# Two-layer encoder: attention mixers and gated convolutional feed-forward blocks

A Trainium2 kernel in Tile, and a series of changes to it. Each change is traced through the code, then its result is given.

The kernel runs two layers, each a mixer followed by `ffn`, on 256 rows of width 2048. Weight blocks are loaded into raw tiles, in `home_unit` partly into `home`, and they or their sums are split by ScalarE and VectorE into a high and a low float32r part. TensorE then multiplies each 128-row slice by each operand block in three matmuls that accumulate in PSUM. Some block products use seven sub-products, whose sums are folded afterwards, in place of eight. The residual lives in tiles of tags `h0` and `h1`, one slot each; `put_away` moves it to DRAM, so the feed-forward up loop can use those slots for other tiles. Generators in `pending` and `beside` interleave the side work with the matmuls, and Tile orders every access and gives out the slots.

## The inputs

The reference program's inputs, by name, type and shape:

~~~text
x: float32 [1, 256, 2048]
a_w_qkv: float32 [1, 2048, 3072]
a_w_o: float32 [1, 2048, 2048]
a_q_gain: float32 [1, 128]
a_k_gain: float32 [1, 128]
b_w_qkv: float32 [1, 2048, 9216]
b_w_o: float32 [1, 3072, 2048]
rel_bias: float32 [32, 24]
mix_norm: float32 [2, 2048]
ffn_norm: float32 [2, 2048]
w_up: float32 [2, 2048, 11264]
conv_w: float32 [2, 3, 11264]
conv_b: float32 [2, 11264]
w_down: float32 [2, 5632, 2048]
final_norm: float32 [2048]
~~~

## The kernel

This version passes the check below. Parts that the changes do not touch are left out, as marked.

~~~python
from contextlib import ExitStack
from functools import partial
import concourse.bass as bass
import concourse.tile as tile
from concourse import mybir
from concourse._compat import with_exitstack
F32 = mybir.dt.float32
F32R = mybir.dt.float32r
AF = mybir.ActivationFunctionType
ALU = mybir.AluOpType
AX = mybir.AxisListType
P = 128
D = 2048
NT = 256
NKT = D // P
EPS = 1e-6
NPAIR = 11
NROW = 32 * NPAIR
HALVES = ((0, 6), (6, 11))
SCALE = 128.0 ** -0.5
NRAW, NHL = 4, 4
AHEAD = 60
UP = 1, 2, 4, 6, 8
MIX = (0, 1), (0, 2), (1, 1), (1, 2)
MIX_ORDER = (1, 0), (2, 0), (3, 0), (1, 1), (2, 1), (0, None), (3, 1)
EVEN = range(0, 16, 2)
UP_ORDER = (1, 0), (2, 0), (3, 0), (0, None), (1, 1), (2, 1), (3, 1)
NWARM = 11
QC = [(q, c) for q in range(4) for c in range(4)]
BY_POOL, BY_ACT, BY_DVE = QC[:7], QC[7:13], QC[13:]
@with_exitstack
def tile_encoder(ctx: ExitStack, tc: tile.TileContext, x, xT, w_a, w_ao, q_gain, k_gain, w_b, w_bo,
                 rel_bias, gains, w_up, conv, w_down, final_norm, rope, ident_c, onehot, out):
    nc = tc.nc
    PS = bass.MemoryType.PSUM
    cpool = ctx.enter_context(tc.tile_pool(name="cpool", bufs=1))
    hpool = ctx.enter_context(tc.tile_pool(name="hpool", bufs=1))
    spool = ctx.enter_context(tc.tile_pool(name="spool", bufs=1))
    small = ctx.enter_context(tc.tile_pool(name="small", bufs=2))
    accp = ctx.enter_context(tc.tile_pool(name="accp", bufs=4, space=PS))
    psp = ctx.enter_context(tc.tile_pool(name="psp", bufs=4, space=PS))
    dpool = ctx.enter_context(tc.tile_pool(name="dpool", bufs=1, space=bass.MemoryType.DRAM))
    ident = cpool.tile([P, P], F32, name="ident")
    gain = cpool.tile([P, 4, NKT], F32, name="gain")
    nhalf = cpool.tile([P, 8], F32, name="nhalf")
    act0 = cpool.tile([P, 8], F32, name="act0")
    nc.gpsimd.memset(nhalf, -0.5)
    nc.scalar.dma_start(gain, gains)
    nc.scalar.activation(act0, nhalf, AF.Copy)
    nc.gpsimd.dma_start(ident, ident_c)
    h = {}
    small.tile([P, 8], F32, name="space", bufs=1)
    uid = [0]
    def nm(s):
        uid[0] += 1
        return f"{s}_{uid[0]}"
    def h_cols(c0, c1):
        i = c0 // 1024
        if i not in h:
            h[i] = hpool.tile([P, 2, 1024], F32, tag=f"h{i}", name=nm("h"))
        return h[i][:, :, c0 % 1024:(c1 - 1) % 1024 + 1]
    def h_of(n):
        return h_cols(n * 512, (n + 1) * 512)
    away = [dpool.tile([P, 2, 1024], F32, name=f"away{i}") for i in range(2)]
    more, splits = [False], [0]
    def put_away(i):
        nc.gpsimd.dma_start(away[i], h.pop(i))
    def fetch(i):
        nc.gpsimd.dma_start(h_cols(1024 * i, 1024 * i + 1024), away[i])
    def new_split():
        splits[0] += 1
        if more[0] and splits[0] % 5 == 0:
            t = hpool.tile([P, 4, 512], F32R, tag="h1", name=nm("w"))
            return t[:, :2], t[:, 2:]
        return [spool.tile([P, 2, 512], F32R, tag=t, name=nm(t), bufs=NHL) for t in ("wh", "wl")]
    def ps_tile():
        return psp.tile([P, 512], F32, tag="ps", name=nm("ps"))
    turn = [0]
    def copy(o, i):
        turn[0] ^= 1
        if turn[0]:
            nc.scalar.activation(o, i, AF.Copy)
        else:
            nc.vector.tensor_copy(o, i)
    pending, spare, beside = [], [], []
    def start(gen):
        if next(gen, StopIteration) is not StopIteration:
            pending.append(gen)
    def step(mid=False):
        if mid:
            beside[:] = [g for g in beside if next(g, StopIteration) is not StopIteration]
            return
        while pending:
            if next(pending[0], StopIteration) is not StopIteration:
                return
            pending.pop(0)
        if spare and next(spare[0], StopIteration) is StopIteration:
            spare.pop(0)
    def drain(keep=0):
        while len(pending) > keep or beside:
            step(True)
            if len(pending) > keep:
                step()
    extra, count = [None], [0]
    def raw_tile():
        count[0] += 1
        if extra[0] and count[0] % 3 == 0:
            pool, tags = extra[0]
            tags.append(tags.pop(0))
            return pool.tile([P, 2, 512], F32, tag=tags[0], name=nm("raw"), bufs=2 if len(tags) == 1 else 1)
        return spool.tile([P, 2, 512], F32, tag="raw", name=nm("raw"), bufs=NRAW)
    newest, evac = [None], [None]
    def of_m(x, m):
        return x[m] if isinstance(x, tuple) else x[:, m * P:(m + 1) * P]
    def feed(accs, lhs, kg, wap, first, last, by_m=False, pieces=1, mid=None, begun=()):
        raws, w = [], 2048 // pieces
        for i in range(max(pieces, 2)):
            if pieces < 4 or i % 2 == 0:
                raws.append(raw_tile())
            w = min(w, 1024)
            r = raws[-1].rearrange("p a c -> p (a c)")
            k = i % 2 if pieces == 4 else 0
            nc.sync.dma_start(r[:, k * w:(k + 1) * w], wap[:, i * w:(i + 1) * w])
            if mid is not None:
                mid(i)
        def mms(order):
            for m, kt in order:
                (wh, wl), j = hls[kt // 2], kt % 2
                xh, xl = lhs[4 * kg + kt][:2]
                st, sp = first and kt == 0 and m not in begun, last and kt == 3
                xh, xl = of_m(xh, m), of_m(xl, m)
                nc.tensor.matmul(accs[m], xh, wh[:, j, :], start=st, stop=False)
                nc.tensor.matmul(accs[m], xh, wl[:, j, :], start=False, stop=False)
                nc.tensor.matmul(accs[m], xl, wh[:, j, :], start=False, stop=sp)
        hls = []
        for s in range(2):
            wh, wl = new_split()
            r = raws[s]
            with tc.high_priority(offset=AHEAD):
                for i in range(max(pieces // 2, 1)):
                    c = slice(i, i + 1) if pieces == 4 else slice(0, 2)
                    nc.scalar.activation(wh[:, c], r[:, c], AF.Copy)
                    newest[0] = nc.vector.tensor_tensor(wl[:, c], r[:, c], wh[:, c].bitcast(F32), ALU.subtract)
            hls.append((wh, wl))
            if not by_m:
                for kt in (2 * s, 2 * s + 1):
                    mms([(m, kt) for m in range(2)])
                    step(kt % 2 == 0)
        if by_m:
            mms([(m, kt) for m in range(2) for kt in range(4)])
    def new_acc():
        return [accp.tile([P, 512], F32, tag="acc", name=nm("acc")) for _ in range(2)]
    def project(w, n, lhs, kgs, by_m=False):
        accs = new_acc()
        for i, kg in enumerate(kgs):
            end = i == len(kgs) - 1
            feed(accs, lhs, kg, w[n, kg], i == 0, end, by_m and end)
        return accs
    def fast_unit(acc, pick, wap0, wap1, begun, end, spot):
        def load(wap, i):
            r = raw_tile()
            nc.sync.dma_start(r.rearrange("p a c -> p (a c)"), wap[:, i * 1024:(i + 1) * 1024])
            return r
        b11, b21, b22, b12 = load(wap0, 0), load(wap0, 1), load(wap1, 1), load(wap1, 0)
        t1, t2, t4 = (b11, b22, b21) if spot is None else (spot(i) for i in range(3))
        sums = {3: (t1, b11, b12), 5: (b12, b12, b22), 7: (t2, t1, b22), 6: (t4, t2, b21)}
        for i, (q, r) in enumerate(((1, b11), (2, b21), (3, b22), (5, t1), (7, b12), (6, t2), (4, t4))):
            wh, wl = new_split()
            with tc.high_priority(offset=AHEAD):
                if q in sums:
                    nc.vector.tensor_tensor(*sums[q], ALU.add)
                nc.scalar.activation(wh, r, AF.Copy)
                newest[0] = nc.vector.tensor_tensor(wl, r, wh.bitcast(F32), ALU.subtract)
            xh, xl = pick[q]
            for j in range(2):
                st = q not in begun and j == 0
                sp = q in end and j == 1
                a, b = (x[j] if isinstance(x, tuple) else x[:, j] for x in (xh, xl))
                nc.tensor.matmul(acc[q], a, wh[:, j], start=st, stop=False)
                nc.tensor.matmul(acc[q], a, wl[:, j], start=False, stop=False)
                nc.tensor.matmul(acc[q], b, wh[:, j], start=False, stop=sp)
            begun.add(q)
            if spot is not None:
                step(i % 2 == 0)
    def home_unit(acc, pick, wap0, wap1, begun, home):
        def flat(x):
            return x.rearrange("p a c -> p (a c)")
        def product(q, r, end=()):
            wh, wl = new_split()
            with tc.high_priority(offset=AHEAD):
                nc.scalar.activation(wh, r, AF.Copy)
                newest[0] = nc.vector.tensor_tensor(wl, r, wh.bitcast(F32), ALU.subtract)
            xh, xl = pick[q]
            for j in range(2):
                st, sp = q not in begun and j == 0, q in end and j == 1
                a, b = (x[j] if isinstance(x, tuple) else x[:, j] for x in (xh, xl))
                nc.tensor.matmul(acc[q], a, wh[:, j], start=st, stop=False)
                nc.tensor.matmul(acc[q], a, wl[:, j], start=False, stop=False)
                nc.tensor.matmul(acc[q], b, wh[:, j], start=False, stop=sp)
            begun.add(q)
        def total(o, x, y):
            with tc.high_priority(offset=AHEAD):
                nc.vector.tensor_tensor(o, x, y, ALU.add)
        t1, b12 = home[:, :2], home[:, 2:]
        nc.sync.dma_start(flat(t1), wap0[:, :1024])
        nc.sync.dma_start(flat(b12), wap1[:, :1024])
        nc.gpsimd.dma_start(flat(b12), wap1[:, 1024:], accum_op=ALU.add)
        product(1, t1, (1,))
        nc.gpsimd.dma_start(flat(t1), wap1[:, :1024], accum_op=ALU.add)
        def rest(end):
            b21, b22 = raw_tile(), raw_tile()
            nc.sync.dma_start(flat(b21), wap0[:, 1024:])
            nc.sync.dma_start(flat(b22), wap1[:, 1024:])
            product(2, b21, end)
            product(3, b22, end)
            total(b22, t1, b22)
            product(5, t1, end)
            product(7, b12, end)
            total(b21, b22, b21)
            product(6, b22, end)
            product(4, b21, end)
        return rest
    def fold(acc, n0, n1, one, two):
        def hs(m, n):
            return h_of(n)[:, m]
        tt = nc.vector.tensor_tensor
        a, v, w, c = one[:, 0], one[:, 1], two[:, 0], two[:, 1]
        nc.scalar.activation(a, acc[1], AF.Copy)
        yield
        tt(v, acc[6], a, ALU.subtract)
        tt(w, acc[7], v, ALU.add)
        yield
        tt(c, acc[5], v, ALU.add)
        tt(v, acc[5], w, ALU.add)
        yield
        tt(hs(0, n0), hs(0, n0), a, ALU.add)
        tt(hs(1, n0), hs(1, n0), w, ALU.subtract)
        yield
        tt(hs(0, n1), hs(0, n1), c, ALU.add)
        tt(hs(1, n1), hs(1, n1), v, ALU.add)
    def fold_away(acc, side, one, two):
        tt = nc.vector.tensor_tensor
        a, w, c, v = one[:, 0], one[:, 1], two[:, 0], two[:, 1]
        if side == 0:
            nc.scalar.activation(a, acc[1], AF.Copy)
            tt(v, acc[6], a, ALU.subtract)
            tt(w, acc[7], v, ALU.add)
            tt(c, acc[5], v, ALU.add)
            tt(v, acc[5], w, ALU.add)
            tt(a, acc[2], a, ALU.add)
            tt(w, acc[4], w, ALU.subtract)
        else:
            tt(c, acc[3], c, ALU.add)
            tt(v, acc[8], v, ALU.add)
    def pair(wd, ns, lhs, order, spot, folds, post, hurry=0, ready=None):
        (a2, a4), (a3, a8) = new_acc(), new_acc()
        acc, begun = {2: a2, 3: a3, 4: a4, 8: a8}, set()
        sides = [a2, a4], [a3, a8]
        fasts = [kg for kg, side in order if side is None]
        added, done = [], []
        def finish(side):
            added.append(side)
            if post is not None:
                return add_residual(sides[side], ns[side])
            if side == 0:
                done[:] = folds()
            fold_away(acc, side, *done)
            c = ns[side] * 512
            nc.gpsimd.dma_start(away[c // 1024][:, :, c % 1024:c % 1024 + 512], done[side], accum_op=ALU.add)
        def closing():
            yield from fold(acc, *ns, *folds())
            for side in range(2 if post else 0):
                yield
                while side not in added:
                    yield
                post(ns[side])
        for i, (kg, side) in enumerate(order):
            while ready is not None and kg not in ready:
                step()
            if i == 1 and post is not None and 1 not in h:
                fetch(1)
            if side is None:
                if kg == fasts[0]:
                    while beside:
                        step(True)
                    while ready is not None and "u" not in ready:
                        step()
                    acc.update({q: ps_tile() for q in (1, 5, 6, 7)})
                later = {s for _, s in order[i + 1:]}
                end = [q for q, s in ((1, None), (5, None), (6, None), (7, None), (2, 0), (4, 0), (3, 1))
                       if not later & {None, s}]
                fast_unit(acc, lhs[-1 - kg], wd[ns[0], kg], wd[ns[1], kg], begun, end, spot)
                if kg == fasts[-1]:
                    if post is not None:
                        beside.append(closing())
                    if 0 not in later:
                        finish(0)
                continue
            mine = ((2, 4), (3, 8))[side]
            end = not any(s in (side, None) for _, s in order[i + 1:])
            feed(sides[side], lhs, kg, wd[ns[side], kg], not begun.issuperset(mine), end,
                 begun=[m for m in range(2) if mine[m] in begun])
            begun.update(mine)
            for _ in range(hurry):
                if pending:
                    step()
            if end:
                finish(side)
    def project_last(w, n, lhs, kgs, first_done, last_done):
# ... lines 310 to 313 left out
        for kg in kgs[-2:]:
            hls = []
            for i in range(2):
                raw = raw_tile()
                wh, wl = (spool.tile([P, 2, 512], F32R, tag=t, name=nm(t), bufs=NHL) for t in ("wh", "wl"))
# ... lines 319 to 341 left out
        last_done(accs[1], parts)
    def project2(w, n0, n1, lhs, kgs, late, first_done, hook=None, cuts=(), drained=()):
        a0, a1 = new_acc(), new_acc()
        cuts = (0, *cuts, len(kgs) - late, len(kgs))
        for c0, c1 in zip(cuts, cuts[1:]):
            part, end = range(c0, c1), c1 == len(kgs)
            if end:
                drain()
                for gen in drained:
                    start(gen())
            for accs, n in ((a0, n0), (a1, n1)):
                for i in part:
                    kg = kgs[i]
                    mid = hook and hook(n == n0, kg)
                    feed(accs, lhs, kg, w[n, kg], i == 0, i == len(kgs) - 1,
                         pieces=4 if hook and i < 2 else 2 if hook else 1, mid=mid)
                if end and n == n0:
                    first_done(a0)
        return a1
    def split_in_order(hi, lo, src):
        tc.keep_in_program_order(nc.scalar.activation(hi, src, AF.Copy))
        tc.keep_in_program_order(nc.vector.tensor_tensor(lo, src, hi.bitcast(F32), ALU.subtract))
    def split(hi, lo, src):
        if lo is None:
            copy(hi, src)
            return
        nc.scalar.activation(hi, src, AF.Copy)
        nc.vector.tensor_tensor(lo, src, hi.bitcast(F32), ALU.subtract)
    def split_scaled(hi, lo, src, sc):
        nc.scalar.activation(hi, src, AF.Copy, scale=sc)
        if lo is None:
            return
        nc.vector.scalar_tensor_tensor(lo, src, sc, hi.bitcast(F32), ALU.mult, ALU.subtract)
# ... lines 375 to 382 left out
    def pair_tile(pool, shape, tag, bufs=1, whole=False):
        if whole:
            return pool.tile(shape, F32, tag=tag + "h", name=nm(tag), bufs=bufs), None
        return tuple(pool.tile(shape, F32R, tag=tag + c, name=nm(tag + c), bufs=bufs) for c in "hl")
    def new_hT(kt):
        t = hpool.tile([P, 2 * NT], F32R, tag=f"x{kt}", name=nm("xh"))
        return t[:, :NT], t[:, NT:], t
    def pair_slot(kt, shape, dt=F32, name="pr"):
        return hpool.tile(shape, dt, tag=f"a{kt // 2}", name=nm(name))
    def new_slots(kts):
# ... lines 393 to 397 left out
        return slots
    def sumsq_cols(ss, n, junk):
        for m in range(2):
            nc.scalar.activation(junk(), h_of(n)[:, m], AF.Square,
                                 accum_out=ss[:, m, n:n + 1])
    def quad_tile(pool, tag, bufs=1):
        return pool.tile([P, 4, 8, 32], F32, tag=tag, name=nm("quad"), bufs=bufs)
    def wide_tile(pool, tag, bufs=1):
        return pool.tile([P, 8, P], F32, tag=tag, name=nm("wide"), bufs=bufs)
    def quad_T(quad, at, src):
        nc.vector.transpose(quad[:, :, at, :], src.rearrange("p (x c t) -> p c x t", c=4, t=32))
    def quad_move(o, quad, qcs=QC):
        for q, c in qcs:
            nc.gpsimd.tensor_copy(o[32 * c:32 * c + 32, :, 32 * q:32 * q + 32],
                                  quad[32 * q:32 * q + 32, c])
    def block_T(o, s, b, g):
        rows, cols = slice(32 * g, 32 * g + 32), slice(32 * b, 32 * b + 32)
        nc.vector.transpose(o[cols].rearrange("p a (m t) -> p a m t", m=2)[:, :, :, rows],
                            s[rows].rearrange("p m (a c) -> p a m c", c=P)[:, :, :, cols])
    next_space = [None]
    def quad_place(o, quad, which, pool):
        for i in which:
# ... lines 420 to 423 left out
            else:
                nc.scalar.activation(dst, src, AF.Copy)
    def late_transpose(hT, n, g, pool, tag, new_quad):
        def put(kt, src):
            hT[kt] = new_hT(kt)
            split_scaled(*hT[kt][:2], src, gain[:, g, kt:kt + 1])
# ... lines 430 to 462 left out
    def rsqrt_mean(dst, ss, n, eps=EPS):
        w = ss.shape[-1]
        ms = small.tile([P, w], F32, tag="ms", name=nm("ms"))
        nc.vector.tensor_scalar(ms, ss, 1.0 / n, eps, op0=ALU.mult, op1=ALU.add)
        nc.gpsimd.tensor_tensor(dst, ms, nhalf[:, :w], ALU.pow)
    warm = spool.tile([P, 2, 512], F32R, tag="wl", name="warm", bufs=NHL)
# ... lines 469 to 472 left out
    def finish_rstd(ss):
        tot = small.tile([P, 2], F32, tag="tot", name=nm("tot"))
        nc.vector.tensor_reduce(tot, ss, axis=AX.X, op=ALU.add)
        rstd = small.tile([P, 2], F32, tag="rstd", name=nm("rstd"))
        rsqrt_mean(rstd, tot, D)
        return rstd
    def add_residual(accs, n):
        for m in range(2):
            hs = h_of(n)[:, m]
            nc.vector.tensor_tensor(hs, accs[m], hs, ALU.add)
    def new_ss():
        return small.tile([P, 2, 4], F32, tag="ss", name=nm("ss"))
    def junk_of(pool):
        return lambda: pool.tile([P, 512], F32, tag="junk", name=nm("junk"))
    def load_taps(l):
        cr = spool.tile([P, 3, P], F32, tag="cr", name=nm("cr"), bufs=1)
        cw = spool.tile([P, NROW], F32, tag="cw", name=nm("cw"), bufs=1)
# ... lines 490 to 500 left out
    def evac_scaled(pool, accs, rstd, bufs=2):
        o = pool.tile([P, 2, 512], F32, tag="stg", name=nm("stg"), bufs=bufs)
        for m in range(2):
            evac[0] = nc.scalar.activation(o[:, m, :], accs[m], AF.Copy, scale=rstd[:, m:m + 1])
        return o
    def sums_begun(lhs, kg, r, st, wait=0):
        for _ in range(wait):
            yield
        for j in range(4):
            hi, lo = lhs[4 * kg + j][:2]
            with tc.issue_after(newest[0].ins):
                nc.vector.tensor_tensor(r[:, j], hi.bitcast(F32), lo.bitcast(F32), ALU.add)
            if j == 1:
                yield
        v = r.rearrange("p (b j) (m t) -> p b j m t", b=2, m=2)
        st = st.rearrange("p i (j t) -> p i j t", j=2)
        a11, a21, a12, a22 = v[:, 0, :, 0], v[:, 0, :, 1], v[:, 1, :, 0], v[:, 1, :, 1]
        yield
        for o, x, y in ((0, a21, a22), (2, a21, a11), (1, a11, st[:, 0]), (3, a12, st[:, 1])):
            nc.vector.tensor_tensor(st[:, o], x, y, ALU.subtract)
        yield
    def sums_made(lhs, kg, at, st, picks):
        own = [pair_slot(at + 2 * i, [P, 4, 2, P], F32R, "s") for i in range(2)]
        split_in_order(*own, st.rearrange("p i (j t) -> p i j t", j=2))
        pick = {q: tuple(tuple(lhs[4 * kg + b + j][i][:, m * P:(m + 1) * P] for j in range(2)) for i in range(2))
                for q, b, m in ((1, 0, 0), (2, 2, 0), (4, 2, 1))}
        for q, i in ((5, 0), (6, 1), (7, 2), (3, 3)):
            pick[q] = own[0][:, i], own[1][:, i]
        picks[kg] = pick
    def sums(lhs, kg, at, r, st, picks):
        yield from sums_begun(lhs, kg, r, st)
        sums_made(lhs, kg, at, st, picks)
    def up_pair(w, ns, lhs, order, picks, junk, fold_tile, first_done, home=None):
        (a2, a4), (a3, a8) = new_acc(), new_acc()
        acc, begun = {2: a2, 3: a3, 4: a4, 8: a8}, set()
        if home is not None:
            acc[1] = ps_tile()
            rest = home_unit(acc, picks[0], w[ns[0], 0], w[ns[1], 0], begun, home)
        sides = (a2, a4), (a3, a8)
        tt = nc.vector.tensor_tensor
        for i, (kg, side) in enumerate(order):
            later = {s for _, s in order[i + 1:]}
            if side is None:
                acc.update({q: ps_tile() for q in (1, 5, 6, 7) if q not in acc})
                end = [q for q, s in ((1, None), (5, None), (6, None), (7, None), (2, 0), (4, 0), (3, 1))
                       if not later & {None, s}]
                if home is not None:
                    rest(end)
                else:
                    fast_unit(acc, picks[kg], w[ns[0], kg], w[ns[1], kg], begun, end, None)
            else:
                mine = ((2, 4), (3, 8))[side]
                feed(sides[side], lhs, kg, w[ns[side], kg], not begun.issuperset(mine),
                     not later & {side, None}, begun=[m for m in range(2) if mine[m] in begun])
                begun.update(mine)
            if 0 in begun or not begun >= {1, 2} or later & {0, None}:
                continue
            begun.add(0)
            a, t = junk(), fold_tile()
            v, w_ = t[:, 0], t[:, 1]
            nc.scalar.activation(a, acc[1], AF.Copy)
            with tc.issue_after(newest[0].ins):
                tt(v, acc[6], a, ALU.subtract)
                tt(w_, acc[7], v, ALU.add)
                tt(a2, a2, a, ALU.add)
                tt(a4, a4, w_, ALU.subtract)
            first_done((a2, a4))
            tt(v, acc[5], v, ALU.add)
            tt(w_, acc[5], w_, ALU.add)
        tt(a3, a3, v, ALU.add)
        tt(a8, a8, w_, ALU.add)
        return a3, a8
    def ffn(l, hT, ss_in, cw, g_next, last, side=None):
        with tc.tile_pool(name=nm("fpool"), bufs=1) as fp:
            junk = junk_of(fp)
            next_space[0] = fp, ("quad", 2), ("cv", 1)
            quad_tile(fp, "quad", 2)
            wide_tile(fp, "cv")
            fp.tile([P, 6, 2, P], F32R, tag="sx", name=nm("sx"), bufs=2)
# ... lines 580 to 582 left out
            part = small.tile([P, 2], F32, tag="part", name=nm("part"), bufs=1)
            hTn, ss = {}, new_ss()
            fins = []
            def fin(c0, c1):
                return fins[c0 // 512][:, c0 % 512:(c1 - 1) % 512 + 1]
            def load_fin():
                for n in range(4):
                    fins.append(hpool.tile([P, 512], F32, tag=f"x{n}", name=nm("fin")))
                    nc.gpsimd.dma_start(fins[n], final_norm[n * 512:(n + 1) * 512].partition_broadcast(P))
            def tap(n, j, i):
                k = 16 * n + 4 * (0, 2, 1, 3)[i] + j
                return cw[:, k:k + 1]
            def u_tile(i):
                return fp.tile([P, 4 * 2 * 129], F32, tag=f"u{i}", name=nm("u"))
            us = []
            def spot(i):
                return u_tile(i)[:, :1024].rearrange("p (a c) -> p a c", a=2)
            def folds():
                return [fp.tile([P, 2, 512], F32, tag=t, name=nm("fold")) for t in ("stg", "st")]
            def st_tile():
                return fp.tile([P, 2, 512], F32, tag="st", name=nm("fold"))
            def new_us():
                us[:] = [u_tile(i).rearrange("p (j m t) -> p j m t", j=4, m=2) for i in range(3)]
                for u in us:
                    nc.gpsimd.memset(u[:, :, 0, P:], 0.0)
            def halves(v):
                return v.rearrange("p (m t) -> p m t", m=2)
            def conv(blk):
# ... lines 611 to 617 left out
                for j in range(4):
# ... lines 619 to 622 left out
                    if j == 1:
                        yield
            def turned(s, u, at_once=False):
                quad = quad_tile(fp, "quad", 2)
                for m in range(2):
                    quad_T(quad, slice(m, 8, 2), s[:, m])
                def move(i, put):
                    q, c = QC[i]
                    put(u[32 * c:32 * c + 32, :, :, 32 * q:32 * q + 32],
                        quad[32 * q:32 * q + 32, c].rearrange("p (j m) t -> p j m t", m=2))
# ... lines 633 to 638 left out
            def gate_gen(accs, blk, value):
# ... lines 640 to 642 left out
                if value is not None:
# ... lines 644 to 647 left out
                    yield from product(value)
            def product(value):
                n, u, cv, cg, _, _ = value
                yield from conv((n, u, cv))
                nc.vector.tensor_tensor(cv, cg, cv, ALU.mult)
            def value_gen(accs, blk, gate, last):
# ... lines 654 to 663 left out
                yield from turned(s, blk[1])
                wait = 5 if last is None or gate[0] + 1 in UP else 4 if gate[0] in UP else 2
                if gate[0] + 1 in UP and last is not None and last[5] // 4 in fast:
                    for _ in range(wait):
# ... lines 668 to 695 left out
            def combined(cv, k0):
                v = cv.rearrange("p (b j) (m t) -> p b j m t", b=2, m=2)
                st = fp.tile([P, 4, 2, P], F32, tag="quad", name=nm("st"), bufs=2)
# ... lines 699 to 702 left out
                sx = fp.tile([P, 6, 2, P], F32R, tag="sx", name=nm("sx"), bufs=2)
# ... lines 704 to 725 left out
            def next_u():
                us.append(us.pop(0))
                return us[0]
# ... lines 729 to 731 left out
            for hf, (p0, p1) in enumerate(HALVES):
# ... lines 733 to 737 left out
                for p in range(p0, p1):
                    k0 = 4 * (p - p0)
                    cg = fp.tile([P, 4, NT], F32, tag="cg", name=nm("cg"))
                    cv = fp.tile([P, 4, NT], F32, tag="cv", name=nm("cv"))
                    gate, value = (p, next_u(), cg), (NPAIR + p, next_u(), cv, cg, slots, k0)
                    def gate_done(accs, gate=gate, last_value=last_value):
                        gen = gate_gen(accs, gate, last_value)
                        if gate[0] in UP:
                            next(gen)
                            beside.append(gen)
                        else:
                            start(gen)
                    first = partial(sums, hT, 0, 16, cg, cv, picks)
                    if p == p0 and hf == 1:
                        sums_made(hT, 0, 16, early[1], picks)
                    if p == 0:
                        va = project2(w_up[l], 0, NPAIR, hT, kgs, 1, gate_done, None, (), [first])
                    elif p in UP:
                        va = up_pair(w_up[l], (p, NPAIR + p), hT, UP_ORDER, picks, junk, st_tile, gate_done,
                                     hpool.tile([P, 4, 512], F32, tag="h0", name=nm("home")))
                    else:
                        gate_done(project(w_up[l], p, hT, kgs))
                        va = project(w_up[l], NPAIR + p, hT, kgs)
                    extra[0] = fp, ["raw2"]
                    more[0] = True
                    start(value_gen(va, value, gate, last_value))
                    last_value = value
                    if p == 1 and side is not None:
                        spare.append(side())
                more[0] = False
                start(flush(last_value))
                def post(n):
                    if hf == 1 and last:
                        for m in range(2):
                            hs = h_of(n)[:, m]
                            nc.scalar.activation(junk(), hs, AF.Square, accum_out=ss[:, m, n:n + 1])
                            nc.gpsimd.tensor_tensor(hs, hs, fin(n * 512, (n + 1) * 512), ALU.mult)
                        if n == 2:
                            nc.vector.tensor_reduce(part, ss[:, :, :3], axis=AX.X, op=ALU.add)
                            nc.vector.tensor_scalar(part, part, 1.0 / D, EPS, op0=ALU.mult, op1=ALU.add)
                    elif hf == 1:
                        sumsq_cols(ss, n, junk)
                        start(late_transpose(hTn, n, g_next, fp, "cg", lambda: quad_tile(fp, "quad", 2)))
                def done(accs, n):
                    add_residual(accs, n)
                    post(n)
                def square_into(hs, sc):
                    nc.vector.scalar_tensor_tensor(junk()[:, :hs.shape[-1]], hs, 1.0, hs, ALU.mult, ALU.mult,
                                                   accum_out=sc)
                def root(sc, base):
                    ms = small.tile([P, 1], F32, tag="ms", name=nm("ms"))
                    nc.vector.tensor_scalar(ms, sc, 1.0 / D, base, op0=ALU.mult, op1=ALU.add)
                    r = small.tile([P, 1], F32, tag="rstd", name=nm("rstd"))
# ... lines 791 to 801 left out
                def send(m, c0, c1, eng):
                    eng.dma_start(outv[m, :, c0:c1], h_cols(c0, c1)[:, m])
# ... lines 804 to 813 left out
                def last_out(acc, parts):
                    hs = h_of(3)[:, 1]
                    nc.vector.tensor_tensor(hs, acc, hs, ALU.add)
                    s2 = small.tile([P, 2], F32, tag="s2", name=nm("s2"), bufs=1)
# ... lines 818 to 820 left out
                    base = small.tile([P, 1], F32, tag="base", name=nm("base"), bufs=1)
# ... lines 822 to 841 left out
                if hf == 0:
                    for ns in (0, 1), (2, 3):
                        if ns[0] == 2:
                            early = [fp.tile([P, 4, NT], F32, tag=t, name=nm(t)) for t in ("cg", "cv")]
# ... lines 846 to 873 left out
        return hTn, ss
    def out_proj(w, slots, kgs, late, g_next, junk, pool, tag, new_quad, cuts=(), units=None):
        hTn, ss = {}, new_ss()
        def post(n):
            sumsq_cols(ss, n, junk)
            start(late_transpose(hTn, n, g_next, pool, tag, new_quad))
            if n % 2:
                put_away(n // 2)
        def done(accs, n):
            add_residual(accs, n)
            post(n)
# ... lines 885 to 921 left out
    def evac_split(pool, accs, rstd, whole=None):
        hi, lo = pair_tile(pool, [P, 2, 512], "v") if whole is None else (whole, None)
        for m in range(2):
            split_scaled(hi[:, m, :], lo if lo is None else lo[:, m, :], accs[m], rstd[:, m:m + 1])
        return hi, lo
    def heads_T(o, s):
        for hp in range(2):
            if hp:
                yield
            t = ps_tile()
            for j in range(2):
                for m in range(2):
                    i = 2 * hp + j
                    nc.tensor.transpose(t[:, j * NT + m * P:j * NT + (m + 1) * P],
                                        s[:, m, i * P:(i + 1) * P], ident)
            hi, lo = (v[:, 2 * hp:2 * hp + 2, :].rearrange("p a c -> p (a c)") for v in o)
            with tc.high_priority(offset=AHEAD):
                split(hi, lo, t)
    def heads_T_dve(o, s, pool, tag):
        hi, lo = o
        t = hi if lo is None else pool.tile([P, 4, NT], F32, tag=tag, name=nm("tT"))
# ... lines 943 to 949 left out
    def mixer_a():
        with tc.tile_pool(name="apool", bufs=1) as ap:
# ... lines 952 to 954 left out
            rp = ap.tile([P, 2, 2, P], F32, tag="pTh", name="rp", bufs=4)
            gbs = ap.tile([P, 4, P], F32, tag="pTl", name="gbs", bufs=4)
            tabs = {}
            rstd = []
            def tables():
                nc.sync.dma_start(rp, rope)
                for i, (nme, g) in enumerate((("k", k_gain), ("q", q_gain))):
                    gb = gbs[:, i, :]
                    nc.sync.dma_start(gb, g.partition_broadcast(P))
                    ct = ap.tile([P, 2, P], F32, name="ct_" + nme)
                    st = ap.tile([P, 2, P], F32, name="st_" + nme)
# ... lines 966 to 973 left out
            def load_xT(n):
                xt = ap.tile([P, 4, NT], F32, tag=("qTh", "qTl", "vh", "vl")[n], name=nm("xt"))
                def load(j0, j1):
                    nc.sync.dma_start(xt[:, j0:j1, :], xT[:, 4 * n + j0:4 * n + j1, :])
                def prep(j):
                    kt = 4 * n + j
                    hT[kt] = new_hT(kt)
                    split_scaled(*hT[kt][:2], xt[:, j, :], gain[:, 0, kt:kt + 1])
# ... lines 982 to 987 left out
                def mid(i):
                    if i < 3:
                        load(i + 1, i + 2)
                    prep(i)
                return mid
            def load_x(n):
                nc.sync.dma_start(h_of(n),
                                  x[:, n * 512:(n + 1) * 512].rearrange("(p m) c -> p m c", m=2))
                sumsq_cols(ss_in, n, junk)
# ... lines 997 to 1010 left out
            def qk_post(accs, which, keep, scale=1.0, spread=False):
                s = evac_scaled(ap, accs, rstd[0], 1)
                ct, st = tabs[which]
                ssq = small.tile([P, 8], F32, tag="ssq", name=nm("ssq"))
                r = small.tile([P, 8], F32, tag="rqk", name=nm("rqk"), bufs=3)
                ro = ap.tile([P, 2, 512], F32, tag="ro", name=nm("ro"))
                t2 = ap.tile([P, 2, 512], F32, tag="t2", name=nm("t2"))
# ... lines 1018 to 1043 left out
            def k_gen(accs):
# ... lines 1045 to 1053 left out
                yield from heads_T_dve(kT, ro, ap, "t2")
            va = project2(w_a, 4, 5, hT, kgs, 1, lambda a: start(k_gen(a)), hook)
            v = evac_split(ap, va, rstd[0])
            cw, turn = load_taps(0)
            start(turn)
# ... lines 1059 to 1066 left out
            def weigh(g, ro, rq, rqv, qT):
                prs = []
                for _ in heads_T(qT, ro):
                    pass
                if g == 3:
                    yield
                for i in range(4):
                    yield
                    s = ps_tile()
                    for m in range(2):
                        mm3(s[:, m * NT:(m + 1) * NT], qT, kT,
                            (slice(None), i, slice(m * P, (m + 1) * P)), (slice(None), g), True, True)
                    mx = small.tile([P, 2], F32, tag="mx", name=nm("mx"), bufs=3)
# ... lines 1080 to 1085 left out
                    l = small.tile([P, 2], F32, tag="l", name=nm("l"), bufs=3)
# ... lines 1087 to 1091 left out
                    if (g, i) in ((3, 2), (3, 3)):
                        for m in range(2):
                            nc.scalar.activation(pr[:, m, :], pr[:, m, :], AF.Copy, scale=l[:, m:m + 1])
                    else:
                        nc.gpsimd.tensor_tensor(pr, pr, l[:, :, None].to_broadcast([P, 2, NT]), ALU.mult)
# ... lines 1097 to 1116 left out
            def new_pT():
                return pair_tile(ap, [P, 4, P], "pT", 4)
# ... lines 1119 to 1124 left out
            def by_transfer(g, i, prs):
                quad = yield from turn_pair(i, prs)
                there = dpool.tile([P, 4, 256], F32, tag="there", name=nm("there"), bufs=3)
# ... lines 1128 to 1152 left out
                def pTs():
                    for j in range(2):
                        pT = new_pT()
                        split_in_order(*pT, o[:, 4 * j:4 * j + 4])
                        yield pT
# ... lines 1158 to 1175 left out
    scr = dpool.tile([24, 1024], F32, name="scr")
    def bias_lines():
        oc, oh, ln = (pair_slot(kt, [P, 1024], dt, t) for kt, t, dt in ((22, "oc", F32), (20, "oh", F32R), (14, "ln", F32)))
        nc.gpsimd.dma_start(oc, onehot)
        rb = small.tile([P, 24], F32, name="rb", bufs=1)
# ... lines 1181 to 1184 left out
        rh, rl = (small.tile([P, 24], F32R, name=t, bufs=1) for t in ("rh", "rl"))
# ... lines 1186 to 1196 left out
    def mixer_b(hT, ss_in):
        with tc.tile_pool(name="bpool", bufs=1) as bp:
# ... lines 1199 to 1205 left out
            btg = bp.tile([P, 2, 4, P], F32, tag="btg", name="btg")
            def lines(first, start, n=4):
                return bass.AP(tensor=scr.tensor, offset=scr.offset + first * 1024 + start - (P - 1),
                               ap=[[1, P], [1024, n], [1, P]])
            def biases(hf, g):
                if g == 0:
                    bt0 = [bp.tile([P, 2, 2, NT], F32, tag=f"e{n}", name=nm("bt0")) for n in range(2)]
# ... lines 1213 to 1224 left out
            def tmp():
                return bp.tile([P, 4, NT], F32, tag="pT", name=nm("tmp"), bufs=2)
            def fold_tile():
                return bp.tile([P, 2, 512], F32, tag="vh", name=nm("fold"))
            cw, turn = load_taps(1)
            allp = slice(None)
            for hf in range(2):
                nmx = small.tile([P, 3, 8], F32, tag="nmx", name=nm("nmx"))
                lsum = small.tile([P, 3, 8], F32, tag="lsum", name=nm("lsum"))
                nmv = nmx.rearrange("p g (m a) -> p g m a", m=2)
                probs = []
                e = small.tile([P, 3, 8], F32, tag="e", name=nm("e"))
                def heads(o, s):
                    hi, lo = o
                    t = hi if lo is None else bp.tile([P, 4, NT], F32, tag="vl", name=nm("tT"))
# ... lines 1240 to 1251 left out
                def k_gen(accs, kT):
                    ks = evac_scaled(bp, accs, rstd)
                    yield
                    yield from heads(kT, ks)
                def s_gen(g, accs, kT, bts, nmx=nmx, lsum=lsum, nmv=nmv, probs=probs, e=e):
# ... lines 1257 to 1262 left out
                    W = NT if g == 0 else P
                    for i in range(4):
# ... lines 1265 to 1270 left out
                        lg = bp.tile([P, 2, NT], F32, tag="lg", name=nm("lg"), bufs=2)
# ... lines 1272 to 1292 left out
                    mn = small.tile([P, 8], F32, tag="mn", name=nm("mn"))
# ... lines 1294 to 1303 left out
                def value_stage(hf=hf, probs=probs, e=e, vs=vs):
# ... lines 1305 to 1331 left out
                    def new_quad():
                        return quad_tile(bp, "stg", 2)
                    def round_head(i):
                        both = bp.tile([P, 2, 2 * NT], F32R, tag="pT", name=nm("pT"), bufs=2)
# ... lines 1336 to 1391 left out
                        def k_done(accs, g=g, kTs=kTs):
                            kTs.append(pair_tile(bp, [P, 4, NT], "kT", 1, g > 0))
                            gen = k_gen(accs, kTs[0])
                            next(gen)
                            beside.append(gen)
# ... lines 1397 to 1409 left out
                v12 = [bp.tile([P, 2, 512], F32, tag=f"e{n}", name=nm("v12")) for n in range(2)]
# ... lines 1411 to 1415 left out
            def own(kg):
                return pair_tile(bp, [P, 4, NT], "qT" if kg else "kT")
            def spot(i):
                t = ("vh", 1) if i == 0 else ("pT", 2)
                return bp.tile([P, 2, 512], F32, tag=t[0], name=nm("sum"), bufs=t[1])
            def folds():
                return [bp.tile([P, 2, 512], F32, tag=t, name=nm("fold")) for t in ("btg", "vh")]
# ... lines 1423 to 1458 left out
def _pack(w):
    k, n = w.shape
    return w.reshape(k // 512, 4, P, n // 512, 512).transpose(3, 0, 2, 1, 4).reshape(n // 512, k // 512, P, 2048)
def kernel(**inputs):
# ... lines 1463 to 1493 left out
    for name, v in ins:
        v = np.ascontiguousarray(v)
        arrays[f"in_{name}_dram"] = v
        args.append(nc.dram_tensor(f"in_{name}_dram", v.shape, mybir.dt.from_np(v.dtype), kind="ExternalInput").ap())
    args.append(nc.dram_tensor("out_0_dram", (NT, D), F32, kind="ExternalOutput").ap())
# ... lines 1499 to 1503 left out
~~~

## The check

Each version is built for the chip and then run in the instruction-level simulator with its race detector on. The run must end, and the outputs must be finite and agree with the reference within bounds. A version can fail by a data race (a PSUM bank conflict among them), a semaphore race, a deadlock, NaN or inf, wrong values, a read of memory that it has not written, or a refusal by the build. The simulator fills memory that was never written with NaN and refuses most reads of bytes that still belong to an earlier tile. Tile gives a tile its slot at its first write; tiles of one tag take their slots in the order in which the code first writes them, while other ready work may be reordered; a deadlock over slots is found when the kernel is built.

## Change 1, to the kernel above

~~~diff
--- before.py
+++ after.py
@@ -69,8 +69,8 @@
         nc.gpsimd.dma_start(h_cols(1024 * i, 1024 * i + 1024), away[i])
     def new_split():
         splits[0] += 1
-        if more[0] and splits[0] % 5 == 0:
-            t = hpool.tile([P, 4, 512], F32R, tag="h1", name=nm("w"))
+        if more[0] and splits[0] % 3 == 0:
+            t = hpool.tile([P, 4, 512], F32R, tag=f"h{splits[0] // 3 % 2}", name=nm("w"))
             return t[:, :2], t[:, 2:]
         return [spool.tile([P, 2, 512], F32R, tag=t, name=nm(t), bufs=NHL) for t in ("wh", "wl")]
     def ps_tile():
~~~

The change makes `new_split` take its tile from `hpool` at every third split instead of every fifth, alternating between tags `h0` and `h1` instead of always using `h1`. Two things are to be checked: whether a split tile under tag `h0` can get its slot while `home_unit` uses `home`, and whether no residual tile of `h` holds `h0` or `h1` while `more[0]` is set.

`up_pair` gets `home` under `h0`, which has one slot. `home_unit` writes it by DMA, and `product(7, b12, end)` reads it last. From `product(1, t1, (1,))` to there `new_split` is called eleven times: call 1, six in three `feed` calls, then products 2, 3, 5 and 7. `splits[0] // 3 % 2` names `h0` every sixth call, so one of calls 1 to 6 draws it and waits for `home`.

With calls 1, 4 or 5, `h0` is drawn at call 1, 10 or 11, which splits data inside `home`: the write needs the slot that its own read must free. With calls 2 or 3, matmuls into `a2` and `a4` stall, four later splits fill the four `wh` slots, and `product(5, t1, end)` gets none. Only call 6 avoids both circles at `p` 1; `p` 2 starts 19 calls later and lands on call 5.

Residuals are no obstacle: `put_away` pops them, and `finish` without `post` adds into `away`. The wait for `home` alone never ends.

Verdict: it deadlocks.

Result: the version deadlocked.

~~~text
DeadlockException: Deadlock detected!
Tile w_699_3486 (needed by I-3487, InstActivation from kernel.py::142) is waiting for a slot of tag 'h0' of pool 'hpool' (bufs=1); all of that tag's slots are held by home_679_3377.
Tile w_726_3622 (needed by I-3623, InstActivation from kernel.py::142) is waiting for a slot of tag 'h1' of pool 'hpool' (bufs=1); all of that tag's slots are held by w_711_3546.
Tile raw_739_3734 (needed by I-3735, InstDMACopy from kernel.py::123) is waiting for a slot of tag 'raw2' of pool 'fpool_537' (bufs=2); all of that tag's slots are held by raw_696_3464, raw_725_3620.
Tile raw_751_3792 (needed by I-3793, InstDMACopy from kernel.py::123) is waiting for a slot of tag 'raw' of pool 'spool' (bufs=4); all of that tag's slots are held by raw_724_3618, raw_733_3695, raw_734_3697, raw_740_3736.
[cut]
~~~

## Change 2, to the kernel above

~~~diff
--- before.py
+++ after.py
@@ -238,35 +238,15 @@
         yield
         tt(hs(0, n1), hs(0, n1), c, ALU.add)
         tt(hs(1, n1), hs(1, n1), v, ALU.add)
-    def fold_away(acc, side, one, two):
-        tt = nc.vector.tensor_tensor
-        a, w, c, v = one[:, 0], one[:, 1], two[:, 0], two[:, 1]
-        if side == 0:
-            nc.scalar.activation(a, acc[1], AF.Copy)
-            tt(v, acc[6], a, ALU.subtract)
-            tt(w, acc[7], v, ALU.add)
-            tt(c, acc[5], v, ALU.add)
-            tt(v, acc[5], w, ALU.add)
-            tt(a, acc[2], a, ALU.add)
-            tt(w, acc[4], w, ALU.subtract)
-        else:
-            tt(c, acc[3], c, ALU.add)
-            tt(v, acc[8], v, ALU.add)
     def pair(wd, ns, lhs, order, spot, folds, post, hurry=0, ready=None):
         (a2, a4), (a3, a8) = new_acc(), new_acc()
         acc, begun = {2: a2, 3: a3, 4: a4, 8: a8}, set()
         sides = [a2, a4], [a3, a8]
         fasts = [kg for kg, side in order if side is None]
-        added, done = [], []
+        added = []
         def finish(side):
+            add_residual(sides[side], ns[side])
             added.append(side)
-            if post is not None:
-                return add_residual(sides[side], ns[side])
-            if side == 0:
-                done[:] = folds()
-            fold_away(acc, side, *done)
-            c = ns[side] * 512
-            nc.gpsimd.dma_start(away[c // 1024][:, :, c % 1024:c % 1024 + 512], done[side], accum_op=ALU.add)
         def closing():
             yield from fold(acc, *ns, *folds())
             for side in range(2 if post else 0):
@@ -277,8 +257,6 @@
         for i, (kg, side) in enumerate(order):
             while ready is not None and kg not in ready:
                 step()
-            if i == 1 and post is not None and 1 not in h:
-                fetch(1)
             if side is None:
                 if kg == fasts[0]:
                     while beside:
~~~

The change deletes `fold_away` and the accumulating DMA into `away`, makes `finish` call `add_residual` in every case, and removes the `fetch(1)` call from `pair`. Two things are to be checked: whether products `acc[1]`, `acc[5]`, `acc[6]` and `acc[7]` reach the residual when `post` is None, and whether each tile that `h_of` returns to `add_residual` holds the residual `put_away` stored.

`fold` adds `acc[1]`, `acc[5]`, `acc[6]` and `acc[7]`, and `closing()`, which calls it, is appended only under `if post is not None:`. Without `fold_away`, a call with no `post` adds only `sides[side]`, so four products are lost. That is a fault of values, which needs a run to show.

`put_away` popped `h[0]`, so `h_of` in the first half's `add_residual` makes a new tile under `h0`, which no printed line loads. Before its contents matter, its slot does. The tile stays in `h`, and the second half's `add_residual` and `post` use it again, so it holds the only `h0` slot through `p` 6 to 10.

At `p` 6 `up_pair` needs `h0` for `home`. `product(1, t1, (1,))` waits for `home`, and so does the first write of its `wh` tile. Tiles of one tag are first written in code order, so no later split gets a `wh` slot. The second half's `pair` needs such slots before it can make its accesses to `h[0]`. The circle closes while building.

Verdict: it deadlocks.

Result: the version deadlocked.

~~~text
DeadlockException: Deadlock detected!
Tile home_1148_5971 (needed by I-5977, InstDMACopy from kernel.py::205) is waiting for a slot of tag 'h0' of pool 'hpool' (bufs=1); all of that tag's slots are held by h_1033_5437.
Tile raw_1177_6102 (needed by I-6104, InstDMACopy from kernel.py::212) is waiting for a slot of tag 'raw2' of pool 'fpool_537' (bufs=2); all of that tag's slots are held by raw_1156_5991, raw_1163_6029.
Tile raw_1178_6103 (needed by I-6105, InstDMACopy from kernel.py::213) is waiting for a slot of tag 'raw' of pool 'spool' (bufs=4); all of that tag's slots are held by raw_1157_5993, raw_1162_6027, raw_1168_6063, raw_1169_6065.
If the tiles on a line above must be live at the same time, raise bufs= for their tag or give some of them another tag.
  line 1477, in kernel: with _tile.TileContext(nc) as tc:
~~~

## Change 3, to the kernel above

~~~diff
--- before.py
+++ after.py
@@ -530,24 +530,18 @@
     def sums(lhs, kg, at, r, st, picks):
         yield from sums_begun(lhs, kg, r, st)
         sums_made(lhs, kg, at, st, picks)
-    def up_pair(w, ns, lhs, order, picks, junk, fold_tile, first_done, home=None):
+    def up_pair(w, ns, lhs, order, picks, junk, fold_tile, first_done):
         (a2, a4), (a3, a8) = new_acc(), new_acc()
         acc, begun = {2: a2, 3: a3, 4: a4, 8: a8}, set()
-        if home is not None:
-            acc[1] = ps_tile()
-            rest = home_unit(acc, picks[0], w[ns[0], 0], w[ns[1], 0], begun, home)
         sides = (a2, a4), (a3, a8)
         tt = nc.vector.tensor_tensor
         for i, (kg, side) in enumerate(order):
             later = {s for _, s in order[i + 1:]}
             if side is None:
-                acc.update({q: ps_tile() for q in (1, 5, 6, 7) if q not in acc})
+                acc.update({q: ps_tile() for q in (1, 5, 6, 7)})
                 end = [q for q, s in ((1, None), (5, None), (6, None), (7, None), (2, 0), (4, 0), (3, 1))
                        if not later & {None, s}]
-                if home is not None:
-                    rest(end)
-                else:
-                    fast_unit(acc, picks[kg], w[ns[0], kg], w[ns[1], kg], begun, end, None)
+                fast_unit(acc, picks[kg], w[ns[0], kg], w[ns[1], kg], begun, end, None)
             else:
                 mine = ((2, 4), (3, 8))[side]
                 feed(sides[side], lhs, kg, w[ns[side], kg], not begun.issuperset(mine),
@@ -753,8 +747,7 @@
                     if p == 0:
                         va = project2(w_up[l], 0, NPAIR, hT, kgs, 1, gate_done, None, (), [first])
                     elif p in UP:
-                        va = up_pair(w_up[l], (p, NPAIR + p), hT, UP_ORDER, picks, junk, st_tile, gate_done,
-                                     hpool.tile([P, 4, 512], F32, tag="h0", name=nm("home")))
+                        va = up_pair(w_up[l], (p, NPAIR + p), hT, UP_ORDER, picks, junk, st_tile, gate_done)
                     else:
                         gate_done(project(w_up[l], p, hT, kgs))
                         va = project(w_up[l], NPAIR + p, hT, kgs)
~~~

The change removes the `home` tile from `up_pair`, so the block is computed by `fast_unit` from four raw tiles instead of by `home_unit` with accumulating DMAs. Two things are to be checked: whether the in-place sums over `b11`, `b12`, `b21` and `b22` give each `acc[q]` its right operand, and whether the four raw tiles and four `ps` tiles get slots without a circular wait.

With `spot` None, `t1, t2, t4` are `b11, b22, b21`. At `q` 3 `b11` becomes b11+b12, at 5 `b12` becomes b12+b22, at 7 `b22` becomes b11+b12+b22, and at 6 `b21` becomes the sum of all four. Each overwrite is traced after the reads of the old value. So `acc[1]`, `acc[2]`, `acc[3]` get b11, b21, b22; `acc[5]` gets b11+b12, `acc[7]` b12+b22, `acc[6]` b11+b12+b22, `acc[4]` all four. With the left sides from `sums_begun`, `acc[5]` + `acc[6]` - `acc[1]` + `acc[3]` is a11·b12 + a12·b22, as the fold needs.

Four consecutive `raw_tile()` calls place at most two tiles on `raw2`, which has two slots, and at most three on `raw`, which has four. Earlier holders are freed by earlier splits. The four `ps` tiles equal the four `psp` slots; `step` is skipped when `spot` is None, so no generator asks for another inside the unit. Their readers, `nc.scalar.activation(a, acc[1], AF.Copy)` and the `tt` lines, come before the next `feed`, and every wait in the lines printed points to earlier code.

Verdict: it passes the check.

Result: the version passed the check.

## Change 4, on top of change 3

This one passes the check and is taken as given; later changes start from it.

~~~diff
--- before.py
+++ after.py
@@ -20,7 +20,7 @@
 SCALE = 128.0 ** -0.5
 NRAW, NHL = 4, 4
 AHEAD = 60
-UP = 1, 2, 4, 6, 8
+UP = 2, 4, 6, 8
 MIX = (0, 1), (0, 2), (1, 1), (1, 2)
 MIX_ORDER = (1, 0), (2, 0), (3, 0), (1, 1), (2, 1), (0, None), (3, 1)
 EVEN = range(0, 16, 2)
@@ -69,8 +69,8 @@
         nc.gpsimd.dma_start(h_cols(1024 * i, 1024 * i + 1024), away[i])
     def new_split():
         splits[0] += 1
-        if more[0] and splits[0] % 5 == 0:
-            t = hpool.tile([P, 4, 512], F32R, tag="h1", name=nm("w"))
+        if more[0] and splits[0] % 3 == 0:
+            t = hpool.tile([P, 4, 512], F32R, tag=f"h{splits[0] // 3 % 2}", name=nm("w"))
             return t[:, :2], t[:, 2:]
         return [spool.tile([P, 2, 512], F32R, tag=t, name=nm(t), bufs=NHL) for t in ("wh", "wl")]
     def ps_tile():
@@ -182,44 +182,6 @@
             begun.add(q)
             if spot is not None:
                 step(i % 2 == 0)
-    def home_unit(acc, pick, wap0, wap1, begun, home):
-        def flat(x):
-            return x.rearrange("p a c -> p (a c)")
-        def product(q, r, end=()):
-            wh, wl = new_split()
-            with tc.high_priority(offset=AHEAD):
-                nc.scalar.activation(wh, r, AF.Copy)
-                newest[0] = nc.vector.tensor_tensor(wl, r, wh.bitcast(F32), ALU.subtract)
-            xh, xl = pick[q]
-            for j in range(2):
-                st, sp = q not in begun and j == 0, q in end and j == 1
-                a, b = (x[j] if isinstance(x, tuple) else x[:, j] for x in (xh, xl))
-                nc.tensor.matmul(acc[q], a, wh[:, j], start=st, stop=False)
-                nc.tensor.matmul(acc[q], a, wl[:, j], start=False, stop=False)
-                nc.tensor.matmul(acc[q], b, wh[:, j], start=False, stop=sp)
-            begun.add(q)
-        def total(o, x, y):
-            with tc.high_priority(offset=AHEAD):
-                nc.vector.tensor_tensor(o, x, y, ALU.add)
-        t1, b12 = home[:, :2], home[:, 2:]
-        nc.sync.dma_start(flat(t1), wap0[:, :1024])
-        nc.sync.dma_start(flat(b12), wap1[:, :1024])
-        nc.gpsimd.dma_start(flat(b12), wap1[:, 1024:], accum_op=ALU.add)
-        product(1, t1, (1,))
-        nc.gpsimd.dma_start(flat(t1), wap1[:, :1024], accum_op=ALU.add)
-        def rest(end):
-            b21, b22 = raw_tile(), raw_tile()
-            nc.sync.dma_start(flat(b21), wap0[:, 1024:])
-            nc.sync.dma_start(flat(b22), wap1[:, 1024:])
-            product(2, b21, end)
-            product(3, b22, end)
-            total(b22, t1, b22)
-            product(5, t1, end)
-            product(7, b12, end)
-            total(b21, b22, b21)
-            product(6, b22, end)
-            product(4, b21, end)
-        return rest
     def fold(acc, n0, n1, one, two):
         def hs(m, n):
             return h_of(n)[:, m]
@@ -1061,8 +1023,6 @@
                 prs = []
                 for _ in heads_T(qT, ro):
                     pass
-                if g == 3:
-                    yield
                 for i in range(4):
                     yield
                     s = ps_tile()
~~~

## Change 5, on top of change 4

~~~diff
--- before.py
+++ after.py
@@ -200,35 +200,15 @@
         yield
         tt(hs(0, n1), hs(0, n1), c, ALU.add)
         tt(hs(1, n1), hs(1, n1), v, ALU.add)
-    def fold_away(acc, side, one, two):
-        tt = nc.vector.tensor_tensor
-        a, w, c, v = one[:, 0], one[:, 1], two[:, 0], two[:, 1]
-        if side == 0:
-            nc.scalar.activation(a, acc[1], AF.Copy)
-            tt(v, acc[6], a, ALU.subtract)
-            tt(w, acc[7], v, ALU.add)
-            tt(c, acc[5], v, ALU.add)
-            tt(v, acc[5], w, ALU.add)
-            tt(a, acc[2], a, ALU.add)
-            tt(w, acc[4], w, ALU.subtract)
-        else:
-            tt(c, acc[3], c, ALU.add)
-            tt(v, acc[8], v, ALU.add)
     def pair(wd, ns, lhs, order, spot, folds, post, hurry=0, ready=None):
         (a2, a4), (a3, a8) = new_acc(), new_acc()
         acc, begun = {2: a2, 3: a3, 4: a4, 8: a8}, set()
         sides = [a2, a4], [a3, a8]
         fasts = [kg for kg, side in order if side is None]
-        added, done = [], []
+        added = []
         def finish(side):
+            add_residual(sides[side], ns[side])
             added.append(side)
-            if post is not None:
-                return add_residual(sides[side], ns[side])
-            if side == 0:
-                done[:] = folds()
-            fold_away(acc, side, *done)
-            c = ns[side] * 512
-            nc.gpsimd.dma_start(away[c // 1024][:, :, c % 1024:c % 1024 + 512], done[side], accum_op=ALU.add)
         def closing():
             yield from fold(acc, *ns, *folds())
             for side in range(2 if post else 0):
~~~

The change deletes `fold_away` and the accumulating DMA into `away`, and makes `finish` call `add_residual` whether or not `post` is None, keeping `fetch(1)`. Two things are to be checked: whether the `h` tiles that `add_residual` reads have been loaded from `away` when `post` is None, and whether `fold` adds `acc[1]`, `acc[5]`, `acc[6]` and `acc[7]` to the residual in every call of `pair`.

`h_cols` only calls `hpool.tile` when `i` is not in `h`, and `put_away` had popped both entries. In `pair` the load `fetch(1)` stands behind `post is not None`, so without `post` it loads nothing before `add_residual` reads the new tile. `closing()` is also appended only with a `post`, so there `fold` never adds `acc[1]`, `acc[5]`, `acc[6]` and `acc[7]`. Both are faults that need a run to show; slots are settled earlier, at the build.

For `hf == 0`, `ns` (0, 1) and (2, 3) now create `h[0]` and `h[1]` under `h0` and `h1`, one slot each. They stay in `h` and keep their slots, because the second half's `add_residual` and `post` use them again.

After `p` 6 `more[0]` is True, and every third `new_split` asks for `h0` or `h1`. At `p` 7 each of two `project` calls makes eight splits, so each has at least two that wait for `h[0]` or `h[1]`. Their matmuls never issue, later matmuls into the same accumulators wait behind them, and the first call's later splits fill all four `wh` slots. The second half's `pair` needs such slots before the last accesses to `h[0]` and `h[1]`. Each side waits for the other.

Verdict: it deadlocks.

Result: the version deadlocked.

~~~text
DeadlockException: Deadlock detected!
Tile w_1209_6344 (needed by I-6345, InstActivation from kernel.py::142) is waiting for a slot of tag 'h0' of pool 'hpool' (bufs=1); all of that tag's slots are held by h_1014_5405.
Tile raw_1226_6459 (needed by I-6460, InstDMACopy from kernel.py::123) is waiting for a slot of tag 'raw2' of pool 'fpool_537' (bufs=2); all of that tag's slots are held by raw_1207_6340, raw_1213_6377.
Tile w_1216_6395 (needed by I-6396, InstActivation from kernel.py::142) is waiting for a slot of tag 'h1' of pool 'hpool' (bufs=1); all of that tag's slots are held by h_1115_5886.
Tile wh_1230_6493 (needed by I-6495, InstActivation from kernel.py::142) is waiting for a slot of tag 'wh' of pool 'spool' (bufs=4); all of that tag's slots are held by wh_1210_6359, wh_1214_6379, wh_1219_6414, wh_1221_6432.
[cut]
~~~
